# A change to a kernel

A Trainium2 kernel in Tile for eight cores. Each change is traced through the code before it is run; then its result is given, and at the end why.

## The inputs

From the reference program:

~~~python
D_MODEL = 1024
BATCH = 1
SEQ = 256
DEPTH = 2
GRID_W = 64
CTX_LEN = 256
N_MOD = 9
SC_WIDTH = 512
SC_KSIZE = 3
ML_HEADS = 4
ML_DQK = 128
ML_DV = 256
ML_CHUNK = 64
ML_QK_W = ML_HEADS * ML_DQK
ML_V_W = ML_HEADS * ML_DV
DA_HEADS = 4
DA_HALF = 64
DA_DV = 2 * DA_HALF
DA_QK_W = DA_HEADS * 2 * DA_HALF
DA_V_W = DA_HEADS * DA_DV
Q_BLOCK = 128
ROPE_BASE = 10000.0
FFN_HIDDEN = 2816
ALPHA = (2 * DEPTH) ** 0.25
BETA = (8 * DEPTH) ** -0.25
LN_EPS = 1e-5
kernel_name = 'hybrid_conv_mlstm_diffattn_prefix_block'
_drawn_inputs = setup_float32
def setup_float32(seed: int = 0) -> dict:
    key = jax.random.key(0)
    ks = iter(jax.random.split(key, 32))
    def nrm(shape, s):
        return jax.random.normal(next(ks), shape, jnp.float32) * s
    n_in = sum(mixer_split_sizes())
    f_off = 3 * SC_WIDTH + 2 * ML_QK_W + 2 * ML_V_W + 2 * ML_HEADS
    forget_bias = jnp.tile(jnp.linspace(3.0, 6.0, ML_HEADS, dtype=jnp.float32), 2)
    return {
        'x': nrm((BATCH, SEQ, D_MODEL), 1.0),
        'c': nrm((BATCH, D_MODEL), 1.0),
        'ctx': nrm((BATCH, CTX_LEN, D_MODEL), 1.0),
        'c_ctx': nrm((D_MODEL,), 1.0),
        'w_ada': nrm((DEPTH, D_MODEL, N_MOD * D_MODEL), 0.5 * D_MODEL ** -0.5),
        'b_ada': nrm((DEPTH, N_MOD * D_MODEL), 0.02),
        'ln_g': 1.0 + nrm((DEPTH, 3, D_MODEL), 0.02),
        'ln_b': nrm((DEPTH, 3, D_MODEL), 0.02),
        'ffn1_up': nrm((DEPTH, D_MODEL, 2 * FFN_HIDDEN), D_MODEL ** -0.5),
        'ffn1_down': nrm((DEPTH, FFN_HIDDEN, D_MODEL), BETA * FFN_HIDDEN ** -0.5),
        'ffn2_up': nrm((DEPTH, D_MODEL, 2 * FFN_HIDDEN), D_MODEL ** -0.5),
        'ffn2_down': nrm((DEPTH, FFN_HIDDEN, D_MODEL), BETA * FFN_HIDDEN ** -0.5),
        'w_in': nrm((DEPTH, D_MODEL, n_in), D_MODEL ** -0.5),
        'b_in': nrm((DEPTH, n_in), 0.02).at[:, f_off:f_off + 2 * ML_HEADS].add(forget_bias),
        'conv_w': nrm((DEPTH, SC_KSIZE, SC_WIDTH), SC_KSIZE ** -0.5),
        'w_sc': nrm((DEPTH, SC_WIDTH, D_MODEL), BETA * SC_WIDTH ** -0.5),
        'w_ml': nrm((DEPTH, ML_V_W, D_MODEL), BETA * ML_V_W ** -0.5),
        'w_da': nrm((DEPTH, DA_V_W, D_MODEL), BETA * DA_V_W ** -0.5),
        'w_o': nrm((DEPTH, D_MODEL, D_MODEL), BETA * D_MODEL ** -0.5),
        'lam_q1': nrm((DEPTH, DA_HALF), 0.1),
        'lam_k1': nrm((DEPTH, DA_HALF), 0.1),
        'lam_q2': nrm((DEPTH, DA_HALF), 0.1),
        'lam_k2': nrm((DEPTH, DA_HALF), 0.1),
        'da_norm_g': 1.0 + nrm((DEPTH, DA_DV), 0.02),
    }
def setup_float32(seed=0):
    import zlib
    import numpy as np
    out = dict(_drawn_inputs(seed))
    spreads = {}
    factors = {'lam_q1': 3.371, 'lam_k1': 8.0, 'lam_q2': 8.0, 'lam_k2': 8.0, 'da_norm_g': 45.346}
    for name, (base, spread) in spreads.items():
        noise = np.random.default_rng([zlib.crc32(name.encode()), seed]).standard_normal(out[name].shape)
        drawn = base * np.exp(spread * noise) if base else spread * noise
        out[name] = jnp.asarray(drawn.astype(out[name].dtype))
    for name, factor in factors.items():
        out[name] = (out[name] * factor).astype(out[name].dtype)
    return out
def setup_inputs():
    return {k: jnp.asarray(v).astype(jnp.bfloat16) for k, v in setup_float32(0).items()}
~~~

## The kernel

This version passes the check below. Parts that the changes do not touch are left out, as marked.

~~~python
from contextlib import ExitStack
import math
import numpy as np
import ml_dtypes
from concourse import mybir, bass
from concourse.mybir import ActivationFunctionType as AF, AluOpType as ALU
BF = mybir.dt.bfloat16
F32 = mybir.dt.float32
I32 = mybir.dt.int32
AX = mybir.AxisListType
ALL = ("core_a", "core_b", "hbm")
GROUPS = [list(range(8))]
# ... lines 13 to 18 left out
T = 256
MAGIC = float(0x5F3759DF)
# ... lines 21 to 29 left out
def _tables():
# ... lines 31 to 35 left out
    tri = np.concatenate([trif, trib], axis=1)
# ... lines 37 to 45 left out
    tok = np.arange(256)
# ... lines 47 to 51 left out
def kernel(tc, ins, outs):
# ... lines 53 to 55 left out
    hd = pid // 2
    half = pid % 2
    V, S, P, G, Y = nc.vector, nc.scalar, nc.tensor, nc.gpsimd, nc.sync
    ds = bass.ds
# ... lines 60 to 67 left out
    ):
# ... lines 69 to 82 left out
        def ld(dst, src, dep=None):
# ... lines 84 to 88 left out
            hist.append(i)
# ... lines 90 to 93 left out
        def load_ada(l):
            src = ins["w_ada"][l].rearrange("(k p) n -> p k n", p=128)
            a = wp.tile([128, 8, 384], BF, name="wadaA")
            pieces(a, src[:, :, ds(pid * 384, 384)], 4)
            W["adaA", l] = a
        def load_adb(l):
            src = ins["w_ada"][l].rearrange("(k p) n -> p k n", p=128)
            b = wp.tile([128, 8, 768], BF, name="wadaB")
            pieces(b, src[:, :, ds(pid * 768 + 3072, 768)], 8)
            W["adaB", l] = b
        def load_up(l, i, dep=None):
            u = wp.tile([128, 8, 2 * HID], BF, name="wu", bufs=2)
            src = ins["ffn%d_up" % i][l].rearrange("(k p) n -> p k n", p=128)
            pieces(u[:, :, 0:HID], src[:, :, ds(pid * HID, HID)], 4)
            pieces(u[:, :, HID:2 * HID], src[:, :, ds(pid * HID + FFN, HID)], 4, dep=dep)
# ... lines 109 to 115 left out
        def load_mix(l):
            src = ins["w_in"][l].rearrange("(k p) n -> p k n", p=128)
            wt = wp.tile([128, 8, 272], BF, name="wt%d" % l, tag="wt")
            pieces(wt[:, :, 0:128], src[:, :, ds(hd * 128 + 5648, 128)], 2)
            pieces(wt[:, :, 128:256], src[:, :, ds(pid * 128 + 2560, 128)], 2)
            ld(wt[:, :, 256:272], src[:, :, 4608:4624])
            wf = wp.tile([128, 8, 11, 128], BF, name="wf%d" % l, tag="wf")
            offs = {4: hd * 128 + 2048, 3: hd * 128 + 1536, 7: hd * 128 + 5136, 6: hd * 128 + 4624,
                    1: hd * 128 + 512, 2: hd * 128 + 1024, 0: hd * 128, 5: pid * 128 + 3584,
                    8: pid * 128 + 6160, 9: pid * 128 + 7184, 10: pid * 128 + 8208}
            for b, o in offs.items():
                pieces(wf[:, :, b, :], src[:, :, ds(o, 128)], 2)
            W["wt", l], W["wf", l] = wt, wf
# ... lines 129 to 148 left out
        S.dma_start(out=rowsA[0:3, :], in_=ins["b_ada"][0, ds(pid * 384, 384)].rearrange("(f p) -> f p", p=128))
        S.dma_start(out=rowsA[3:9, :], in_=ins["b_ada"][0, ds(pid * 768 + 3072, 768)].rearrange("(f p) -> f p", p=128))
# ... lines 151 to 153 left out
        brow = ap.tile([128, 2, 272], BF, name="brow")
        lamt = ap.tile([128, 4, 128], BF, name="lamt")
        bi = ins["b_in"]
        wide = lambda a: a.unsqueeze(0).broadcast_to([128] + list(a.shape))
        small = [
# ... lines 159 to 165 left out
            (brow[:, :, 256:272], wide(bi[:, 4608:4624])),
            (rowsB[0:10, :], bi[:, 0:2560].rearrange("l (b n) -> l b n", n=512)[:, :, ds(hd * 128, 128)]),
            (rowsB[10:12, :], bi[:, ds(pid * 128 + 3584, 128)]),
            (rowsB[12:16, :], bi[:, 4624:5648].rearrange("l (b n) -> l b n", n=512)[:, :, ds(hd * 128, 128)]),
            (rowsB[16:22, :], bi[:, 6160:9232].rearrange("l (b n) -> l b n", n=1024)[:, :, ds(pid * 128, 128)]),
            (rowsB[22:28, :], ins["conv_w"][:, :, ds(hd * 128, 128)]),
            (brow[:, :, 0:128], wide(bi[:, ds(hd * 128 + 5648, 128)])),
            (brow[:, :, 128:256], wide(bi[:, ds(pid * 128 + 2560, 128)])),
            (rowsL[96:99, :], ins["b_ada"][1, ds(pid * 384, 384)].rearrange("(f p) -> f p", p=128)),
            (rowsL[99:105, :], ins["b_ada"][1, ds(pid * 768 + 3072, 768)].rearrange("(f p) -> f p", p=128)),
        ]
        def load_small(n):
            for _ in range(n):
                if small:
                    o, i = small.pop(0)
                    G.dma_start(out=o, in_=i)
# ... lines 182 to 204 left out
        identf, tri, mask = cf[:, 0:128], cf[:, 128:384], cf[:, 384:640]
        cosk, sink = cf[:, 640:896], cf[:, 896:1152]
        onesf = ap.tile([128, 256], F32, name="onesf")
        meanf = ap.tile([128, 128], F32, name="meanf")
        V.memset(onesf[:], 1.0)
# ... lines 210 to 219 left out
        pt = pa.tile([128, 1024], BF, name="pa")
        P.transpose(pt[:, 0:16], rowsE[0:16, :], identb[0:16, 0:16])
# ... lines 222 to 225 left out
        V.scalar_tensor_tensor(cth[:], cth[:], 1.0, cT[:], ALU.add, ALU.mult)
# ... lines 227 to 229 left out
        pt = pa.tile([128, 1024], BF, name="pa")
        P.transpose(pt[:, 0:9], rowsA[:, :], identb[0:9, 0:9])
        V.tensor_copy(bada[:, 0, :], pt[:, 0:9])
        mods = {}
        def ada(l, part):
            n = 3 if part == "A" else 6
            w = W["ada" + part, l]
            ps = pa.tile([128, 512], F32, name="pa")
            for j in range(n):
                for k in range(8):
                    P.matmul(ps[:, 2 * j:2 * j + 2], w[:, k, j * 128:(j + 1) * 128], csil[:, k, :],
# ... lines 241 to 243 left out
            dep = V.tensor_tensor(mine[:], ps[:, 0:2 * n].rearrange("p (j s) -> p j s", s=2),
                            bada[:, l, b0:b0 + n].unsqueeze(2).broadcast_to([128, n, 2]), ALU.add)
# ... lines 246 to 252 left out
        def load_x(s):
            xT[s] = tp.tile([128, 8, 8, 32], BF, name="xT%d" % s, tag="rx%d" % s)
            for n in range(2):
                px = pm.tile([128, 1024], BF, name="pm")
                for f in range(8):
                    P.transpose(px[:, f * 128:(f + 1) * 128], xin[s][:, n, f * 128:(f + 1) * 128], identb)
# ... lines 259 to 261 left out
        def load_h(s):
            hres[s] = ap.tile([128, 8, 32], F32, name="hres%d" % s)
            G.tensor_copy(hres[s][:], xT[s][:, ds(pid, 1), :, :].rearrange("p o f t -> p (o f) t"))
# ... lines 265 to 270 left out
        def params():
            pt2 = pa.tile([128, 1024], BF, name="pa")
            P.transpose(pt2[:, 0:105], rowsL[:, :], identb[0:105, 0:105])
            P.transpose(pt2[:, 128:158], rowsB[:, :], identb[0:30, 0:30])
# ... lines 275 to 281 left out
        def bc8(a):
            return a.unsqueeze(2).broadcast_to([128, 8, 32])
# ... lines 284 to 290 left out
        def prep_fold(l, i, l2, m):
            g2 = ap.tile([128, 8, 2], F32, name="fg%d_%d" % (l, i))
            b2 = ap.tile([128, 8, 2], F32, name="fb%d_%d" % (l, i))
            gb = lng(l, i).unsqueeze(2).broadcast_to([128, 8, 2])
            bb = lnb(l, i).unsqueeze(2).broadcast_to([128, 8, 2])
            V.scalar_tensor_tensor(g2[:], mods[l2, m + 1], 1.0, gb, ALU.add, ALU.mult)
            V.scalar_tensor_tensor(b2[:], mods[l2, m + 1], 1.0, bb, ALU.add, ALU.mult)
            V.tensor_tensor(b2[:], b2[:], mods[l2, m], ALU.add)
            fold[l, i] = (g2, b2)
        ug = {}
        sc1 = ap.tile([128, 8, 2], F32, name="sc1")
        V.tensor_scalar(sc1[:], mods[0, 1], 1.0, None, ALU.add)
        def modulate_in(s):
            u = tp.tile([128, 8, 8, 32], BF, name="ug%d" % s)
            for f in range(8):
# ... lines 306 to 308 left out
                else:
                    (G if f == 7 else V).tensor_scalar(u[:, :, f, :], xT[s][:, :, f, :], sc1[:, f, s:s + 1],
                                    mods[0, 0][:, f, s:s + 1], ALU.mult, ALU.add)
# ... lines 312 to 315 left out
        def emit_part(mms, s, gate):
            part = tp.tile([128, 8, 8, 32], BF, name="part%d" % s, tag="part")
            pss = [None] * 8
            def mm(f, lo, hi):
# ... lines 320 to 324 left out
                ps = pss[f][0][:, pss[f][1], :]
                ms = mms(f)
                hi = min(hi, len(ms))
                for b in range(lo, hi):
                    P.matmul(ps, ms[b][0], ms[b][1], start=(b == 0), stop=(b == len(ms) - 1))
# ... lines 330 to 344 left out
            rx = tp.tile([128, 8, T], BF, name="rx%d" % s)
            a2a(rx[:], part[:].rearrange("p r f t -> p r (f t)"), SN[s])
            return rx
        def ffn(l, i, s, gen=None, nle=False):
            def step():
                if gen is not None:
# ... lines 351 to 354 left out
            for b in range(3):
                M = 128 if b < 2 else 96
                ps = pm.tile([128, 2, T], F32, name="pm")
                for j in range(2):
                    c0 = j * HID + b * 128
                    for k in range(8):
                        P.matmul(ps[:M, j, :], wu[:, k, c0:c0 + M], u[:, :, k, :], start=(k == 0), stop=(k == 7))
                    if j == 0:
                        th = tp.tile([128, T], F32, name="th", bufs=2)
                        S.activation(th[:M], ps[:M, 0, :], AF.Tanh, scale=0.5)
                        if b:
                            step()
                V.scalar_tensor_tensor(th[:M], th[:M], 1.0, ps[:M, 0, :], ALU.add, ALU.mult)
                if b == 2:
                    step()
                V.tensor_tensor(hid[:M, b, :], th[:M], ps[:M, 1, :], ALU.mult)
            if nle:
                S.preload_act_table_set("natural_log_exp_and_others")
            step()
            wd = W["down", l, i]
            def mms(f):
                return [(wd[:K, b, f * 128:(f + 1) * 128], hid[:K, b, :]) for b, K in ((0, 128), (1, 128), (2, 96))]
# ... lines 377 to 386 stand in the diff
                P.matmul(acc[:, 0:T], identb, rx[:, r, :], start=(r == 0), stop=(r == 7))
            zz = tp.tile([128, 8, 32], F32, name="zz%d" % s)
            V.scalar_tensor_tensor(zz[:].rearrange("p f t -> p (f t)"), hres[s][:].rearrange("p f t -> p (f t)"),
                                   ALPHA, acc[:, 0:T], ALU.mult, ALU.add)
            sq = tp.tile([128, 8, 32], F32, name="sq%d" % s)
            S.activation(sq[:], zz[:], AF.Square)
            st = tp.tile([128, 64], F32, name="st%d" % s)
            V.tensor_reduce(st[:, 0:32], zz[:].rearrange("p f t -> p t f"), AX.X, ALU.add)
            V.tensor_reduce(st[:, 32:64], sq[:].rearrange("p f t -> p t f"), AX.X, ALU.add)
            yield
            sp = acc[:, T:T + 64]
            P.matmul(sp, meanf[:], st[:], start=True, stop=True)
            mu = tp.tile([128, 2, 32], F32, name="mu%d" % s)
            S.activation(mu[:, 1, :], sp[:, 0:32], AF.Square)
            S.copy(mu[:, 0, :], sp[:, 0:32])
            var = tp.tile([128, 32], F32, name="var%d" % s)
            V.scalar_tensor_tensor(var[:], sp[:, 32:64], EPS, mu[:, 1, :], ALU.add, ALU.subtract)
            if last:
                g2 = lng(l, i)
# ... lines 406 to 419 stand in the diff
                V.tensor_tensor(hres[s][:], sq[:], bc8(b2), ALU.add)
                return
            uo = tp.tile([128, 8, 32], BF, name="uo%d" % s)
            V.tensor_tensor(uo[:], sq[:], bc8(b2), ALU.add)
            u = tp.tile([128, 8, 8, 32], BF, name="ug%d" % s)
            gather(u[:].rearrange("p r f t -> p r (f t)"), uo[:].rearrange("p f t -> p (f t)"), SN[s])
            ug[s] = u
            yield
            G.tensor_tensor(zz[:], zz[:], rsb, ALU.mult)
            G.tensor_tensor(zz[:], zz[:], bc8(lng(l, i)), ALU.mult)
            G.tensor_tensor(hres[s][:], zz[:], bc8(lnb(l, i)), ALU.add)
        def run(gen, n=99):
            for _ in range(n):
                if next(gen, "end") == "end":
                    return
# ... lines 435 to 438 left out
        def prep_misc():
            pr = tp.tile([128, 2, 128], F32, name="lampr", tag="mt0")
            V.tensor_tensor(pr[:], lamt[:, 0:2, :], lamt[:, 2:4, :], ALU.mult)
            V.tensor_reduce(lam[:], pr[:].rearrange("p i (l d) -> p i l d", l=2), AX.X, ALU.add)
            S.activation(lam[:], lam[:], AF.Exp)
            V.tensor_tensor(lamv[:], lam[:, 1, :], lam[:, 0, :], ALU.subtract)
            V.tensor_scalar(hb[:], prm[:], 0.5, None, ALU.mult)
            for l in range(2):
                li = 0.8 - 0.6 * math.exp(-0.3 * l)
                V.tensor_scalar(lamv[:, l:l + 1], lamv[:, l:l + 1], -li, None, ALU.add)
                V.tensor_scalar(dang[:, l:l + 1], prm[:, 28 + l:29 + l], 1.0 - li, None, ALU.mult)
        LNS = math.log(128 ** -0.5)
        class Mix:
            def __init__(self, l, s, full, C=None):
                self.l, self.s, self.full, self.C = l, s, full, C
                self.wt, self.wf = W["wt", l], W["wf", l]
                self.g = {}
                self.X = None
                if C is not None:
                    C.X = self
            def bias(self, b, src=None):
# ... lines 460 to 470 left out
                return (prm if src is None else src)[:, c:c + 1]
            def proj(self, b, rhs, o):
                for k in range(8):
                    P.matmul(o, self.wf[:, k, b, :], rhs(k), start=(k == 0), stop=(k == 7))
            def tok(self):
                l, s = self.l, self.s
                u = ug[s]
                self.vt = vt = tp.tile([128, 2, 257], BF, name="vt%d" % s)
                self.g4 = g4 = tp.tile([128, 2, 4], F32, name="g4%d" % s)
                V.memset(vt[:, :, 256:257], 1.0)
                self.ut = ut = tp.tile([128, 8, T], BF, name="ut%d" % s)
                for rr in range(2):
# ... lines 483 to 499 stand in the diff
                t = tp.tile([128, T], BF, name="p_%s%d" % (nm, self.s))
                S.activation(t[:], ps[:, 0, :], AF.Identity, bias=self.bias(b))
                setattr(self, nm, t)
            def dqp(self):
                ps = pm.tile([128, 2, T], F32, name="pm")
                self.proj(6, lambda k: self.ut[:, k, ds(half * 128, 128)], ps[:, 0, 0:128])
                self.dq = tp.tile([128, 128], BF, name="p_dq%d" % self.s)
                S.activation(self.dq[:], ps[:, 0, 0:128], AF.Identity, bias=self.bias(6))
            def conv(self):
                s = self.s
                halo = lambda k: self.ut[:, k, ds(half * 127, 129)]
                bias = self.bias
                ps = pm.tile([128, 2, T], F32, name="pm")
                self.proj(1, halo, ps[:, 0, 0:129])
                self.proj(2, halo, ps[:, 1, 0:129])
                ps0 = pm.tile([128, 2, T], F32, name="pm")
                self.proj(0, lambda k: self.ut[:, k, ds(half * 128, 128)], ps0[:, 0, 0:128])
                c_sb = tp.tile([128, 129], F32, name="cg%d" % s, tag="cg")
                S.activation(c_sb[:], ps[:, 0, 0:129], AF.Identity, bias=bias(1))
                zb = tp.tile([128, 131], F32, name="zb%d" % s, tag="zb")
                V.memset(zb[:, 0:1], 0.0)
                V.memset(zb[:, 130:131], 0.0)
                V.scalar_tensor_tensor(zb[:, 1:130], ps[:, 1, 0:129], bias(2), c_sb[:], ALU.add, ALU.mult)
                cw = lambda i: self.bias(11 + i)
                ct = tp.tile([128, 128], F32, name="ct%d" % s, tag="ct")
                V.tensor_scalar(ct[:], zb[:, ds(half, 128)], cw(0), None, ALU.mult)
                V.scalar_tensor_tensor(ct[:], zb[:, ds(half + 1, 128)], cw(1), ct[:], ALU.mult, ALU.add)
                V.scalar_tensor_tensor(ct[:], zb[:, ds(half + 2, 128)], cw(2), ct[:], ALU.mult, ALU.add)
                self.yd = tp.tile([128, 256], BF, name="yd%d" % s)
                V.scalar_tensor_tensor(self.yd[:, 128:256], ps0[:, 0, 0:128], bias(0), ct[:], ALU.add, ALU.mult)
            def sig(self, *bs):
                for b in bs:
                    ps = pm.tile([128, 2, T], F32, name="pm")
                    self.proj(b, lambda k: self.ut[:, k, :], ps[:, 0, :])
                    th = tp.tile([128, T], F32, name="gth", bufs=2)
                    S.activation(th[:], ps[:, 0, :], AF.Tanh, bias=self.bias(b, hb), scale=0.5)
                    sg = tp.tile([128, T], BF, name="sg%d_%d" % (b, self.s))
                    V.tensor_scalar(sg[:], th[:], 0.5, 0.5, ALU.mult, ALU.add)
                    self.g[b] = sg
            def rope(self):
                for nm, n in (("dk", T), ("dq", 128)):
                    src = getattr(self, nm)
                    cs = cosk if n == T else cosk[:, ds(half * 128, 128)]
                    sn = sink if n == T else sink[:, ds(half * 128, 128)]
                    pr = pa.tile([128, 512], F32, name="pa")
                    P.matmul(pr[:, 0:n], rot, src[:], start=True, stop=True)
                    t1 = tp.tile([128, n], F32, name="rp1" + nm)
                    G.tensor_tensor(t1[:], src[:], cs, ALU.mult)
                    t2 = tp.tile([128, n], F32, name="rp2" + nm)
                    V.tensor_tensor(t2[:], pr[:, 0:n], sn, ALU.mult)
                    t3 = tp.tile([128, n], BF, name="rr" + nm)
                    V.tensor_tensor(t3[:], t1[:], t2[:], ALU.add)
# ... lines 552 to 587 stand in the diff
                for d in range(2):
                    for tt in range(2):
                        P.transpose(pr[:, d, tt * 128:(tt + 1) * 128], a[:, tt, d:d + 1].broadcast_to([128, 128]), identf)
                self.M = M = tp.tile([128, 2, T], F32, name="gM%d" % s)
                C = self.C
                i0 = 0.0 if C is None else C.M[:, 0, T - 1:T]
                i1 = 0.0 if C is None else C.M[:, 1, 0:1]
                V.tensor_tensor_scan(M[:, 0, :], onesf[:], pr[:, 0, :], i0, ALU.mult, ALU.max)
                V.tensor_tensor_scan(M[:, 1, ::-1], onesf[:, ::-1], pr[:, 1, ::-1], i1, ALU.mult, ALU.max)
                if not self.full:
                    return
                self.MD = MD = tp.tile([128, 2, 2, 128], F32, name="MD%d" % s)
                for d in range(2):
                    G.tensor_tensor(MD[:, d], M[:, d, :].rearrange("p (a b) -> p a b", b=128),
                                    mask[:, d * 128:(d + 1) * 128].unsqueeze(1).broadcast_to([128, 2, 128]), ALU.add)
            def g4e(self):
                s, M, pb = self.s, self.M, self.pb
                for tt in range(2):
                    for d in range(2):
                        P.matmul(pb[:, 4 + tt * 2 + d:5 + tt * 2 + d], M[0:1, d, tt * 128:(tt + 1) * 128],
                                 onesf[0:1, 0:1], start=True, stop=True)
                self.em = em = tp.tile([128, 2, 2], F32, name="em%d" % s)
                V.tensor_tensor(em[:], pb[:, 4:8].rearrange("p (a b) -> p a b", b=2), self.B[:], ALU.add)
                S.activation(em[:], em[:], AF.Exp, scale=-1.0)
            def m1(self):
                s, M, MD, ab, C = self.s, self.M, self.MD, self.ab, self.C
                q, k = self.q, self.k
                if C is not None:
                    psc = pm.tile([128, 2, T], F32, name="pm")
                    for kt in range(2):
                        P.matmul(psc[:, kt, :], C.k[:, kt * 128:(kt + 1) * 128], q[:], start=True, stop=True)
                    Ec = tp.tile([128, 2, 2, T], BF, name="Ec")
                    self.Pc = Pc = Ec
                    for d in range(2):
                        for kt in range(2):
                            S.activation(Ec[:, d, kt, :], M[:, d, :], AF.Exp, bias=C.ab[:, kt, d:d + 1], scale=-1.0)
                        V.tensor_tensor(Pc[:, d], psc[:], Ec[:, d], ALU.mult)
                ps = pm.tile([128, 2, T], F32, name="pm")
                for kt in range(2):
                    P.matmul(ps[:, kt, :], k[:, kt * 128:(kt + 1) * 128], q[:], start=True, stop=True)
                Eo = tp.tile([128, 2, 2, T], BF, name="Eo%d" % s)
                self.Po = Po = Eo
                for d in range(2):
                    ot = 1 - d
                    S.activation(Eo[:, d, d, ot * 128:(ot + 1) * 128], M[:, d, ot * 128:(ot + 1) * 128], AF.Exp,
                                 bias=ab[:, d, d:d + 1], scale=-1.0)
                    for kt in range(2):
                        S.activation(Eo[:, kt, d, kt * 128:(kt + 1) * 128], MD[:, d, kt, :], AF.Exp,
                                     bias=ab[:, kt, d:d + 1], scale=-1.0)
                    V.tensor_tensor(Po[:, d, d, :], ps[:, d, :], Eo[:, d, d, :], ALU.mult)
                    sl = slice(ot * 128, (ot + 1) * 128)
                    V.tensor_tensor(Po[:, ot, d, sl], ps[:, ot, sl], Eo[:, ot, d, sl], ALU.mult)
            def m2(self):
                s, C, Po = self.s, self.C, self.Po
                pns, dns, self.hts = [], [], []
                for tt in range(2):
                    pn = pm.tile([128, 2, T], F32, name="pm")
                    sl = slice(tt * 128, (tt + 1) * 128)
                    for d in range(2):
                        mms = []
                        if C is not None:
                            mms += [(self.Pc[:, d, kt, sl], C.vt[:, kt, 128:257]) for kt in range(2)]
                        kts = [kt for kt in range(2) if (kt <= tt if d == 0 else kt >= tt)]
                        mms += [(Po[:, kt, d, sl], self.vt[:, kt, 128:257]) for kt in kts]
                        for i, (a, b) in enumerate(mms):
                            P.matmul(pn[:, d, 0:129], a, b, start=(i == 0), stop=(i == len(mms) - 1))
                    pns.append(pn)
                    dns.append(tp.tile([128, 2], F32, name="dn%d%d" % (tt, s)))
                for tt in range(2):
                    V.scalar_tensor_tensor(dns[tt][:], pns[tt][:, :, 128], -1.0, self.em[:, tt, :], ALU.mult, ALU.max)
                for tt in range(2):
                    V.tensor_tensor(dns[tt][:], pns[tt][:, :, 128], dns[tt][:], ALU.max)
                for tt in range(2):
                    V.reciprocal(dns[tt][:], dns[tt][:])
                for tt in range(2):
                    hf = tp.tile([128, 128], F32, name="hf%d" % s, bufs=2)
                    S.activation(hf[:], pns[tt][:, 0, 0:128], AF.Copy, scale=dns[tt][:, 0:1])
                    ht = tp.tile([128, 128], BF, name="ht%d" % s, bufs=2)
                    V.scalar_tensor_tensor(ht[:], pns[tt][:, 1, 0:128], dns[tt][:, 1:2], hf[:], ALU.mult, ALU.add)
                    self.hts.append(ht)
            def m3(self):
                pt = pa.tile([128, 1024], BF, name="pa")
                for tt in range(2):
                    P.transpose(pt[:, tt * 128:(tt + 1) * 128], self.hts[tt][:], identb)
                self.ym = tp.tile([128, T], BF, name="ym%d" % self.s)
                V.tensor_tensor(self.ym[:], pt[:, 0:T], self.g[5][:], ALU.mult)
            def d1(self):
                s, q = self.s, self.dq
                self.keys = keys = [self] if self.C is None else [self, self.C]
# ... lines 677 to 680 left out
                for j in range(2):
                    ps = pm.tile([128, 2, T], F32, name="pm")
                    sl = slice(64 * j, 64 * j + 64)
                    for i, kk in enumerate(keys):
                        P.matmul(ps[:, i, :], q[sl, :], kk.dk[sl, :], start=True, stop=True)
                    V.tensor_reduce(mx[:, j:j + 1], ps[:, 0:len(keys), :], AX.XY, ALU.max)
                    V.tensor_scalar(mx[:, j:j + 1], mx[:, j:j + 1], -0.125, None, ALU.mult)
                    S.activation(pe_[:, j, 0:nk], ps[:, 0:len(keys), :].rearrange("p a b -> p (a b)"), AF.Exp,
                                 bias=mx[:, j:j + 1], scale=0.125, accum_out=ssum[:, j:j + 1])
            def d2(self):
                s, ssum, pe_ = self.s, self.ssum, self.pe
                nk = T * len(self.keys)
                nt = nk // 128
                V.reciprocal(ssum[:], ssum[:])
                V.tensor_scalar(ssum[:, 1:2], ssum[:, 1:2], lamv[:, self.l:self.l + 1], None, ALU.mult)
                w0 = tp.tile([128, nk], BF, name="w0%d" % s)
                S.activation(w0[:, 0:nk], pe_[:, 0, 0:nk], AF.Copy, scale=ssum[:, 0:1])
                V.scalar_tensor_tensor(w0[:, 0:nk], pe_[:, 1, 0:nk], ssum[:, 1:2], w0[:, 0:nk], ALU.mult, ALU.add)
                pt = pa.tile([128, 1024], BF, name="pa")
                for i in range(nt):
                    P.transpose(pt[:, i * 128:(i + 1) * 128], w0[:, i * 128:(i + 1) * 128], identb)
                self.wT = wT = tp.tile([128, nk], BF, name="wT%d" % s)
                S.copy(wT[:, 0:nk], pt[:, 0:nk])
            def d3(self):
                s, wT = self.s, self.wT
                nt = 2 * len(self.keys)
                po = pm.tile([128, 2, T], F32, name="pm")
                for i in range(nt):
                    P.matmul(po[:, 0, 0:128], wT[:, i * 128:(i + 1) * 128], self.keys[i // 2].vt[:, i % 2, 0:128],
                             start=(i == 0), stop=(i == nt - 1))
                osq = tp.tile([128, 128], F32, name="osq%d" % s)
                ss = tp.tile([128, 1], F32, name="ss%d" % s)
                S.activation(osq[:], po[:, 0, 0:128], AF.Square, accum_out=ss[:])
# ... lines 714 to 722 stand in the diff
                pt2 = pa.tile([128, 1024], BF, name="pa")
                P.transpose(pt2[:, 0:128], self.on[:], identb)
                V.tensor_scalar(self.yd[:, 0:128], pt2[:, 0:128], dang[:, self.l:self.l + 1], None, ALU.mult)
            def ag_d(self):
                self.yad = tp.tile([128, 8, 256], BF, name="yad%d" % self.s, tag="ya%d" % self.s)
                gather(self.yad[:], self.yd[:], SN[self.s])
            def ag_m(self):
                self.yam = tp.tile([128, 8, 256], BF, name="yam%d" % self.s)
                gather(self.yam[:], self.ym[:], SN[self.s] + "m")
            def o_d(self):
                s, wm = self.s, W["wm", self.l]
                pds = pm.tile([128, 2, T], F32, name="pm")
                for i, (w0, c0) in enumerate(((8, 0), (12, 128))):
                    for k in range(4):
                        P.matmul(pds[:, i, :], wm[:, w0 + k, :], self.yad[:, 2 * k:2 * k + 2, c0:c0 + 128],
                                 start=(k == 0), stop=(k == 3))
                self.mt = mt = tp.tile([128, 2, T], F32, name="mt%d" % s)
                V.tensor_tensor(mt[:, 0, :], pds[:, 0, :], self.g[10][:], ALU.mult)
                V.tensor_tensor(mt[:, 1, :], pds[:, 1, :], self.g[8][:], ALU.mult)
                G.tensor_tensor(mt[:, 1, :], mt[:, 0, :], mt[:, 1, :], ALU.add)
            def o_m(self):
                s, wm, wo, mt = self.s, W["wm", self.l], W["wo", self.l], self.mt
                pml = pm.tile([128, 2, T], F32, name="pm")
                for k in range(8):
                    P.matmul(pml[:, 0, :], wm[:, k, :], self.yam[:, k, :], start=(k == 0), stop=(k == 7))
                V.tensor_tensor(mt[:, 0, :], pml[:, 0, :], self.g[9][:], ALU.mult)
                mb = tp.tile([128, T], BF, name="mb%d" % s)
                V.tensor_tensor(mb[:], mt[:, 0, :], mt[:, 1, :], ALU.add)
                def mms(f):
                    return [(wo[:, f * 128:(f + 1) * 128], mb[:])]
                return emit_part(mms, s, gsc[self.l, 5])
        def prep1():
            ada(1, "A")
            ada(1, "B")
# ... lines 757 to 761 left out
        def start():
            load_x(0)
            yield
            ada(0, "B")
# ... lines 766 to 775 left out
            yield
        rx = {}
        rx[1] = ffn(0, 1, 1, start())
        prep_misc()
        rx[0] = ffn(0, 1, 0, post(0, 0, 1, rx[1]), nle=True)
        C = Mix(0, 1, True)
        X = Mix(0, 0, True, C)
# ... lines 783 to 833 stand in the diff
        ada(1, "A")
        ada(1, "B")
        N = post(0, 1, 1, rx[1])
        run(N, 1)
        X.o_d()
        run(N, 3)
        rx[0] = X.o_m()
        run(N)
# ... lines 842 to 850 left out
        rx[1] = ffn(0, 2, 1, post(0, 1, 0, rx[0]))
        run(prep1())
        rx[0] = ffn(0, 2, 0, post(0, 2, 1, rx[1]))
        rx[1] = ffn(1, 1, 1, post(0, 2, 0, rx[0]))
        rx[0] = ffn(1, 1, 0, post(1, 0, 1, rx[1]), nle=True)
        C = Mix(1, 1, False)
        X = Mix(1, 0, True, C)
# ... lines 858 to 887 stand in the diff
        X.ag_m()
        X.sig(10, 8, 9)
        X.o_d()
        rx[0] = X.o_m()
        run(post(1, 1, 0, rx[0]))
        rx[0] = ffn(1, 2, 0)
        run(post(1, 2, 0, rx[0], last=True))
        fin = tp.tile([32, D], BF, name="fin", tag="ut1")
        for hf in range(2):
            pf = pm.tile([128, 512], F32, name="pm")
            for f in range(4):
                P.transpose(pf[0:32, f * 128:(f + 1) * 128], hres[0][:, hf * 4 + f, :], identf)
# ... lines 900 to 903 left out
~~~

## The check

Each version is built for the chip and then run in the instruction-level simulator with its race detector on. The run must end, and the outputs must be finite and agree with the reference within bounds. A version can fail by a data race, a semaphore race, a deadlock, NaN or inf, wrong values, a read of memory that it has not written, or a refusal by the build. The simulator fills memory that was never written with NaN and refuses most reads of bytes that still belong to an earlier tile. Tile gives a tile its slot at its first write; tiles of one tag take their slots in the order in which the code first writes them, while other ready work may be reordered; a deadlock over slots is found when the kernel is built.

## Change 1, to the kernel above

~~~diff
--- before.py
+++ after.py
@@ -377,10 +377,12 @@
             rx = emit_part(mms, s, gsc[l, 2 if i == 1 else 8])
             step()
             return rx
-        def newton(y, t, v):
-            V.scalar_tensor_tensor(t[:], y[:], -0.5, y[:], ALU.mult, ALU.mult)
-            V.tensor_tensor(t[:], t[:], v[:], ALU.mult)
-            V.scalar_tensor_tensor(y[:], t[:], 1.5, y[:], ALU.add, ALU.mult)
+        def newton(y, t, v, first):
+            if first:
+                G.tensor_scalar(y[:].bitcast(I32), v[:].bitcast(I32), -0.5, MAGIC, ALU.mult, ALU.add)
+            G.scalar_tensor_tensor(t[:], y[:], -0.5, y[:], ALU.mult, ALU.mult)
+            G.tensor_tensor(t[:], t[:], v[:], ALU.mult)
+            G.scalar_tensor_tensor(y[:], t[:], 1.5, y[:], ALU.add, ALU.mult)
         def post(l, i, s, rx, last=False):
             acc = pl.tile([128, 512], F32, name="pl")
             for r in range(8):
@@ -406,14 +408,13 @@
                 b2 = lnb(l, i)
             else:
                 g2, b2 = (t[:, :, s] for t in fold[l, i])
-            G.tensor_tensor(zz[:], zz[:], mu[:, 0, :].unsqueeze(1).broadcast_to([128, 8, 32]), ALU.subtract)
-            G.tensor_tensor(sq[:], zz[:], bc8(g2), ALU.mult)
+            V.tensor_tensor(zz[:], zz[:], mu[:, 0, :].unsqueeze(1).broadcast_to([128, 8, 32]), ALU.subtract)
+            V.tensor_tensor(sq[:], zz[:], bc8(g2), ALU.mult)
             y = tp.tile([128, 32], F32, name="ln%d_y" % s)
             t = tp.tile([128, 32], F32, name="ln%d_t" % s)
-            V.tensor_scalar(y[:].bitcast(I32), var[:].bitcast(I32), -0.5, MAGIC, ALU.mult, ALU.add)
-            newton(y, t, var)
+            newton(y, t, var, True)
+            newton(y, t, var, False)
             yield
-            newton(y, t, var)
             rsb = y[:].unsqueeze(1).broadcast_to([128, 8, 32])
             V.tensor_tensor(sq[:], sq[:], rsb, ALU.mult)
             if last:
@@ -483,17 +484,25 @@
                     V.tensor_copy(
                         ut[:, :, rr * 128:(rr + 1) * 128].rearrange("p f (r t) -> p f r t", t=32),
                         u[:, 4 * rr:4 * rr + 4].rearrange("p r f t -> p f r t"))
+                ps = pa.tile([128, 512], F32, name="pa")
+                for tt in range(2):
+                    for k in range(8):
+                        P.matmul(ps[:, tt * 16:tt * 16 + 16], ut[:, k, tt * 128:(tt + 1) * 128], self.wt[:, k, 256:272],
+                                 start=(k == 0), stop=(k == 7))
+                for tt in range(2):
+                    V.tensor_tensor(
+                        g4[:, tt, :],
+                        ps[:, tt * 16:tt * 16 + 16].rearrange("p (g s) -> p g s", s=4)[:, :, ds(hd, 1)].rearrange("p g s -> p (g s)"),
+                        brow[:, l, 256:272].rearrange("p (g s) -> p g s", s=4)[:, :, ds(hd, 1)].rearrange("p g s -> p (g s)"),
+                        ALU.add)
+            def tokv(self):
+                l, s = self.l, self.s
                 for tt in range(2):
                     ps = pa.tile([128, 512], F32, name="pa")
                     for k in range(8):
-                        P.matmul(ps[:, 0:272], ut[:, k, tt * 128:(tt + 1) * 128], self.wt[:, k, :],
+                        P.matmul(ps[:, 0:256], self.ut[:, k, tt * 128:(tt + 1) * 128], self.wt[:, k, 0:256],
                                  start=(k == 0), stop=(k == 7))
-                    V.tensor_tensor(
-                        g4[:, tt, :],
-                        ps[:, 256:272].rearrange("p (g s) -> p g s", s=4)[:, :, ds(hd, 1)].rearrange("p g s -> p (g s)"),
-                        brow[:, l, 256:272].rearrange("p (g s) -> p g s", s=4)[:, :, ds(hd, 1)].rearrange("p g s -> p (g s)"),
-                        ALU.add)
-                    V.tensor_tensor(vt[:, tt, 0:256], ps[:, 0:256], brow[:, l, 0:256], ALU.add)
+                    V.tensor_tensor(self.vt[:, tt, 0:256], ps[:, 0:256], brow[:, l, 0:256], ALU.add)
             def full_proj(self, b, nm):
                 ps = pm.tile([128, 2, T], F32, name="pm")
                 self.proj(b, lambda k: self.ut[:, k, :], ps[:, 0, :])
@@ -552,36 +561,39 @@
                     setattr(self, nm, t3)
             def g1(self):
                 s, g4 = self.s, self.g4
-                f = g4[:, :, 2:4]
+                f = g4[:, :, 2:4].rearrange("p t d -> p d t")
+                self.lf = lf = tp.tile([128, 6], F32, name="lf%d" % s)
+                V.memset(lf[:, 0:1], 0.0)
+                V.memset(lf[:, 5:6], 0.0)
                 e = tp.tile([128, 2, 2], F32, name="ge%d" % s)
                 S.activation(e[:], f, AF.Abs)
                 S.activation(e[:], e[:], AF.Exp, scale=-1.0)
                 S.activation(e[:], e[:], AF.Ln, bias=1.0)
                 if self.full and self.C is not None and self.l == 0:
                     S.preload_act_table_set("exp_and_others")
-                self.lf = lf = tp.tile([128, 2, 2], F32, name="lf%d" % s)
-                V.scalar_tensor_tensor(lf[:], f, 0.0, e[:], ALU.min, ALU.subtract)
-                self.lsum = tp.tile([128, 2], F32, name="lsum%d" % s)
-                V.tensor_tensor(self.lsum[:], lf[:, 0, :], lf[:, 1, :], ALU.add)
+                V.scalar_tensor_tensor(lf[:, 1:5].rearrange("p (d t) -> p d t", t=2), f, 0.0, e[:], ALU.min, ALU.subtract)
             def g2(self):
                 s, lf = self.s, self.lf
                 self.pb = pb = pl.tile([128, 512], F32, name="pl")
-                for tt in range(2):
-                    for d in range(2):
-                        o = pb[:, tt * 2 + d:tt * 2 + d + 1]
-                        mms = [(tri[:, d * 128:(d + 1) * 128], lf[:, tt, d:d + 1])]
-                        if (d == 0 and tt == 1) or (d == 1 and tt == 0):
-                            mms.append((onesf[:, 0:128], lf[:, 1 - tt, d:d + 1]))
-                        if self.C is not None:
-                            mms.append((onesf[:, 0:128], self.C.lsum[:, d:d + 1]))
-                        for i, (a, b) in enumerate(mms):
-                            P.matmul(o, a, b, start=(i == 0), stop=(i == len(mms) - 1))
+                P.matmul(pb[:, 0:2], tri[:, 0:128], lf[:, 1:3], start=True, stop=False)
+                P.matmul(pb[:, 0:2], onesf[:, 0:128], lf[:, 0:2], start=False, stop=True)
+                P.matmul(pb[:, 2:4], tri[:, 128:256], lf[:, 3:5], start=True, stop=False)
+                P.matmul(pb[:, 2:4], onesf[:, 0:128], lf[:, 4:6], start=False, stop=True)
+                B0 = pb[:, 0:4].rearrange("p (d t) -> p t d", t=2)
+                self.B = B = tp.tile([128, 2, 2], F32, name="gB%d" % s)
+                if self.C is None:
+                    V.tensor_copy(B[:], B0)
+                else:
+                    V.tensor_tensor(B[:], B0, self.C.tot[:].unsqueeze(1).broadcast_to([128, 2, 2]), ALU.add)
                 self.a = a = tp.tile([128, 2, 2], F32, name="ga%d" % s)
-                V.tensor_tensor(a[:], self.g4[:, :, 0:2], pb[:, 0:4].rearrange("p (a b) -> p a b", b=2), ALU.subtract)
-                self.B = tp.tile([128, 2, 2], F32, name="gB%d" % s)
-                V.tensor_copy(self.B[:], pb[:, 0:4].rearrange("p (a b) -> p a b", b=2))
+                V.tensor_tensor(a[:], self.g4[:, :, 0:2], B[:], ALU.subtract)
                 self.ab = tp.tile([128, 2, 2], F32, name="gab%d" % s)
                 V.tensor_scalar(self.ab[:], a[:], LNS, None, ALU.add)
+            def g2c(self):
+                P.matmul(self.pb[:, 8:10], onesf[:, 0:128], self.lf[:, 1:4:2], start=True, stop=False)
+                P.matmul(self.pb[:, 8:10], onesf[:, 0:128], self.lf[:, 2:5:2], start=False, stop=True)
+                self.tot = tp.tile([128, 2], F32, name="tot%d" % self.s)
+                V.tensor_copy(self.tot[:], self.pb[:, 8:10])
             def g3(self):
                 s, a = self.s, self.a
                 pr = pa.tile([128, 2, T], F32, name="pa")
@@ -714,9 +726,8 @@
                 V.tensor_scalar(ss[:], ss[:], 1.0 / 128, EPS, ALU.mult, ALU.add)
                 rr = tp.tile([128, 1], F32, name="rm%d_y" % s)
                 t = tp.tile([128, 1], F32, name="rm%d_t" % s)
-                V.tensor_scalar(rr[:].bitcast(I32), ss[:].bitcast(I32), -0.5, MAGIC, ALU.mult, ALU.add)
-                newton(rr, t, ss)
-                newton(rr, t, ss)
+                newton(rr, t, ss, True)
+                newton(rr, t, ss, False)
                 self.on = tp.tile([128, 128], BF, name="on%d" % s)
                 S.activation(self.on[:], po[:, 0, 0:128], AF.Copy, scale=rr[:, 0:1])
             def d4(self):
@@ -783,51 +794,53 @@
         N = post(0, 0, 0, rx[0])
         C.tok()
         C.full_proj(4, "k")
-        run(N, 1)
         C.g1()
         C.full_proj(3, "q")
         C.g2()
-        run(N, 2)
         C.full_proj(7, "dk")
+        C.g3()
         C.dqp()
         run(N, 1)
-        C.g3()
         C.d1()
+        C.g4e()
+        C.g2c()
+        C.tokv()
+        run(N, 2)
+        C.m1()
+        C.d2()
+        run(N)
+        C.d3()
+        X.tok()
+        C.m2()
+        X.full_proj(4, "k")
+        X.g1()
+        C.d4()
+        X.full_proj(3, "q")
         C.conv()
-        C.g4e()
-        C.m1()
-        run(N)
-        C.d2()
-        X.tok()
-        X.g1()
-        C.d3()
-        X.full_proj(4, "k")
-        C.m2()
-        X.full_proj(3, "q")
-        C.d4()
         C.ag_d()
         X.g2()
+        X.full_proj(7, "dk")
         C.sig(5)
+        X.g3()
         C.m3()
         C.ag_m()
-        X.full_proj(7, "dk")
         X.dqp()
-        X.g3()
         X.rope()
+        X.tokv()
         X.d1()
         X.g4e()
+        C.sig(10, 8)
         X.m1()
         X.conv()
-        C.sig(10, 8)
+        C.o_d()
         X.d2()
         C.sig(9)
-        C.o_d()
         X.d3()
+        rx[1] = C.o_m()
         X.m2()
-        X.sig(5)
         X.d4()
         X.ag_d()
-        rx[1] = C.o_m()
+        X.sig(5)
         X.m3()
         X.ag_m()
         X.sig(10, 8, 9)
@@ -858,30 +871,32 @@
         N = post(1, 0, 0, rx[0])
         C.tok()
         C.full_proj(4, "k")
-        run(N, 1)
         C.g1()
         C.full_proj(7, "dk")
         C.g2()
-        run(N, 3)
+        run(N, 1)
+        C.g2c()
         C.g3()
+        C.tokv()
         run(N)
         X.tok()
+        X.full_proj(7, "dk")
         X.g1()
-        X.full_proj(7, "dk")
         X.dqp()
-        X.rope()
         X.g2()
         X.full_proj(4, "k")
+        X.rope()
+        X.g3()
         X.full_proj(3, "q")
-        X.g3()
         X.d1()
         X.g4e()
+        X.tokv()
         X.m1()
+        X.d2()
         X.conv()
-        X.d2()
         X.d3()
+        X.m2()
         X.sig(5)
-        X.m2()
         X.d4()
         X.ag_d()
         X.m3()
~~~

### Trace

1. The hunks, in order.
 - `newton`: gains `first`. The seed and three steps move from `nc.vector` to `nc.gpsimd`, on tiles `y`, `t`, `v`.
 - `post`: the mean subtract and the `g2` multiply move from G to V. Both Newton passes now run before the second `yield`. Tiles `zz`, `sq`, `mu`, `ln%d_y`, `ln%d_t`.
 - `tok` is split: gate columns 256:272 stay, in one `pa` tile at columns 0:32; `tokv` makes `vt` from columns 0:256.
 - `g1`: `lf` becomes `[128, 6]` with zero columns 0 and 5; `lsum` goes.
 - `g2`: four matmuls into `pb[:, 0:4]`, `B` made before `a`, reading `C.tot`. A new `g2c` writes `pb[:, 8:10]` and `tot`.
 - `d3`: new calls of `newton`.
 - First layer's call order: `C.*`, `X.*` and `run(N, …)` rearranged.
 - Second layer's call order: the same kind of rearrangement.

2. `newton` on GpSimd. Operands: in `post`, `y`, `t` and `var` come from `tp.tile`; in `d3`, `rr` and `t` come from `tp.tile` and `ss` is `tp.tile([128, 1], F32, …)`. `tp` also holds DMA-sized bf16 tiles and operands of G elsewhere (`zz`, `MD`), so it is SBUF. The Trainium skill's PSUM page bars GpSimd from PSUM; none of these operands is there, since `var` is written to SBUF by V from `sp`. Each core reads only its own partitions, so the unsynchronised Q7 cores do not matter here. Is `G.scalar_tensor_tensor` accepted by the builder? The skill does not say; this stays a small open risk.

3. `post` yields. Before: after the reductions, after the first Newton pass, after `gather`. After: after the reductions, after both passes, after `gather`. That is three yields both ways, so `ug[s] = u` is still set during the third `next`. `V.tensor_tensor(zz[:], zz[:], mu…)` reads SBUF only. `rsb` is a view of `y`, formed after the yield, with both passes already traced. This closes.

4. `tok`, trip by trip. tt=0 writes `ps[:, 0:16]`, tt=1 writes `ps[:, 16:32]`, eight matmuls each, one group finished before the next starts. Does tt=1's `start=True` spoil tt=0? It clears bits in the bank, not data, and tt=0 accumulates no further. V then reads both. Each 16 columns as (g=4, s=4) at `hd` gives four values, matching `g4[:, tt, :]`. Closes.

5. `tokv`: `self.ut`, `self.vt` and `brow` exist once `tok` has run, and 256 columns land in `vt[:, tt, 0:256]`; column 256 has the memset. Readers of `vt` are `m2` and `d3`. Layer 0: `C.tokv` precedes `C.d3` and `C.m2`; `X.tokv` precedes `X.d3` and `X.m2`. Layer 1: `C.tokv` and `X.tokv` both precede `X.d3`. Closes.

6. `lf` columns: 1 = (d0,t0), 2 = (d0,t1), 3 = (d1,t0), 4 = (d1,t1). `pb[:, 0:2]` = forward triangle on columns 1,2 plus ones on columns 0,1 = (0, d0t0): tile 1 gains tile 0's sum, as before. `pb[:, 2:4]` = backward triangle on 3,4 plus ones on 4,5 = (d1t1, 0): tile 0 gains tile 1's sum, as before. `B0` views (d,t) as (t,d), fitting `B`. All six columns are written: two memsets and 1:5.

7. `g2c`: `lf[:, 1:4:2]` is columns 1,3 and `lf[:, 2:5:2]` is columns 2,4, so the result is the sum over t per d, equal to the old `lsum` summed over partitions. `tot` must exist before `X.g2`. Layer 0: `C.g2c` follows `C.g4e`, and `X.g2` comes after `C.ag_d`. Layer 1: `C.g2c` comes before `X.tok`. Closes. `pb` columns 0:4, 4:8 and 8:10 are disjoint, and no group there is left open when the next begins.

8. `pl` slots. Layer 0 now writes `C.pb` first, then `acc` in `run(N, 1)`; both are live until `g2c` and `var`. The old order also had `acc` and `C.pb` live together, so the count of two simultaneous holders is not raised. The pool's `bufs` is in left-out lines. `X.pb` is first written after `run(N)` and after `C.g2c`, when both can be released.

9. The first layer's order, checked attribute by attribute for `C`. `tok` gives `ut`, `g4`; `full_proj` gives `k`, `q`, `dk`; `g1` gives `lf`; `g2` gives `pb`, `B`, `a`, `ab`; `g3` gives `M`, `MD`; `dqp` gives `dq`; `d1` has `dq`, `dk`; `g4e` gives `em`; `m1` gives `Po`; `d2` gives `wT`; `d3` gives `on`; `m2` gives `hts`.
 Next is `C.d4()`. Its last line is `V.tensor_scalar(self.yd[:, 0:128], pt2[:, 0:128], dang…)`. Who binds `self.yd`?

10. The only printed binding is in `conv`: `self.yd = tp.tile([128, 256], BF, name="yd%d" % s)`. `__init__` sets `l, s, full, C, wt, wf, g, X` and no `yd`. The `setattr(self, nm, t)` calls take the names `k`, `q`, `dk`, and `rope` rebinds `dk` and `dq`.
 The new order reads `C.d3()`, `X.tok()`, `C.m2()`, `X.full_proj(4, "k")`, `X.g1()`, `C.d4()`, `X.full_proj(3, "q")`, `C.conv()`, `C.ag_d()`. So `C.d4` comes two calls before `C.conv`. The old order had `C.conv()` after `C.d1()` and `C.d4()` much later.
 `C` here is a fresh `Mix(0, 1, True)`, so no earlier `conv` ran on that object. Evaluating `self.yd` raises an attribute error while the kernel is being traced.

11. Can left-out lines save it? The lines left out in `bias` sit between its `def` and its `return`; those in `d1` sit where `nk`, `mx`, `ssum` and `pe_` must be made. Neither is a place for `yd`. Even with some earlier binding, `conv` rebinds `self.yd` to a new tile after `d4`, and `gather(self.yd[:], …)` in `ag_d` would read columns 0:128 of a tile whose half was written only under the earlier binding.

12. The remaining order. `X` in layer 0: `X.conv()` precedes `X.d2`, `X.d3`, `X.d4`, so `X.yd` exists. `C.o_d` follows `C.sig(10, 8)` and `C.ag_d`; `C.o_m` follows `C.sig(9)` and `C.ag_m`. `X.sig(5)` precedes `X.m3`. Layer 1: `X.conv` precedes `X.d4`, and `C` there is not full, with no `d4`. No second fault of this kind.

13. Weighing. The arithmetic of the new gate sums holds, as do the yields and the operand memories. The missing `yd` is met on every run, during construction and before any schedule or simulation, so it precedes the open question about the GpSimd instruction. The expected outcome is that the kernel does not build, stopped at `C.d4()` in the first layer by `self.yd` not yet existing.

Verdict before the run: the build refuses it (chance of passing: 3 in 100).

### Result

The version was refused by the build.

~~~text
ValueError: I-708: Engine Pool is invalid for TensorScalarPtr instruction. Must be DVE. A scalar_tensor_tensor runs only on the Vector engine (DVE), and the compiler refuses the program. Use nc.vector.scalar_tensor_tensor
~~~

## Trying a fix

I-708 refuses `TensorScalarPtr` on engine Pool: a `scalar_tensor_tensor` must run on DVE. Change 1 rewrote `newton` with two `G.scalar_tensor_tensor` calls, and the first is met when `post` advances beyond its first `yield`. Step 2 had left this open. The repair must supply both fused steps in instructions that Pool takes. The product y*y*v, then `tensor_scalar` by -0.5 and 1.5, then a multiply by `y` keeps Newton on `nc.gpsimd`; returning to `nc.vector` would undo the move. The other printed G operations are `tensor_tensor`, `tensor_copy` and `tensor_scalar`. The `yd` fault of steps 9 to 11 was hidden behind this refusal: `C.d4()` uses `self.yd` before `C.conv()` binds it. `C.conv()` therefore goes ahead of `C.d4()`.

~~~diff
--- before.py
+++ after.py
@@ -381,7 +381,8 @@
             if first:
                 G.tensor_scalar(y[:].bitcast(I32), v[:].bitcast(I32), -0.5, MAGIC, ALU.mult, ALU.add)
-            G.scalar_tensor_tensor(t[:], y[:], -0.5, y[:], ALU.mult, ALU.mult)
+            G.tensor_tensor(t[:], y[:], y[:], ALU.mult)
             G.tensor_tensor(t[:], t[:], v[:], ALU.mult)
-            G.scalar_tensor_tensor(y[:], t[:], 1.5, y[:], ALU.add, ALU.mult)
+            G.tensor_scalar(t[:], t[:], -0.5, 1.5, ALU.mult, ALU.add)
+            G.tensor_tensor(y[:], t[:], y[:], ALU.mult)
         def post(l, i, s, rx, last=False):
             acc = pl.tile([128, 512], F32, name="pl")
@@ -815,7 +816,7 @@
         X.full_proj(4, "k")
         X.g1()
+        C.conv()
         C.d4()
         X.full_proj(3, "q")
-        C.conv()
         C.ag_d()
         X.g2()
~~~

No printed Pool instruction is a `scalar_tensor_tensor` any more, and (1.5 - 0.5*y*y*v)*y is the same step up to rounding. `C.conv()` needs only `ut` and the weights, which exist by then, and it binds `yd` before `C.d4()` and `C.ag_d()`. Open risks are the int32 seed through `G.tensor_scalar`, whose bitcast form has no printed Pool precedent, and the slot counts of `pl`, `pa` and `pm` in the new order. These leave a pass more likely than not. Chance of passing: 77 in 100.

The patched version passed the check.

The run confirms the two hunks together; neither was run alone, and the patched version was not run on a chip. The patch cures the refusal and keeps Newton on Pool. It gives up the place of `C.conv()` after `C.d4()`; binding `yd` in `tok` would likely keep it. "The other printed G operations" omits `G.dma_start`. "`C.conv()` needs only `ut` and the weights" omits the biases from `prm`.

## Why change 1 failed

The compiler's rule is that a `scalar_tensor_tensor` runs only on the Vector engine. Where its operands lie and what values they hold play no part. In the kernel before the change both such calls in `newton` were on `V`, which is what protected them.

The second fault has a rule of its own: a Python attribute must be bound before a call that reads it is traced. In the kernel before the change `C.conv()` came ahead of `C.d4()`, and that call order protected `self.yd`.

On a chip. The build refuses this version, so no program exists and nothing reaches a chip.

The trace in hindsight. The outcome was forecast from another cause: step 10's missing `self.yd`, not the engine of `scalar_tensor_tensor`. Step 2 asked the deciding question, "Is `G.scalar_tensor_tensor` accepted by the builder?", and left it as "a small open risk"; the result settles it as refused.

Step 13 is false in "stopped at `C.d4()`": the message reports the Pool instruction. It is also false that the missing `yd` "is met on every run" and "precedes the open question about the GpSimd instruction". `newton` is called before `C.d4()`, in `post` and again in `C.d3()`, and the build ended with the refusal on Pool and not with an attribute error.

Step 10's fault is real in the printed code, since `C.d4()` precedes `C.conv()` and only `conv` binds `yd`. No message shows it, and the patched version lacks it, with `C.conv()` ahead of `C.d4()`.

Step 8 could not settle the `pl` count, because `bufs` stands in left-out lines; the patched version keeps the order of the `pl` tiles and passed.

To carry over. When a change moves an instruction from the Vector engine to GpSimd, check that the instruction itself is allowed there, not only its operands' memory: a `scalar_tensor_tensor` is refused off the Vector engine, while `tensor_tensor` and `tensor_scalar` on GpSimd passed here.
